# A change to a kernel

A Trainium2 kernel in raw Bass. Each change is traced through the code before it is run; then its result is given, and at the end why.

## The inputs

From the reference program:

~~~python
D_MODEL = 1024
BATCH = 1
SEQ = 256
DEPTH = 2
DEC_BATCH = 8
DEC_SEQ = 8
PAST_LEN = 1024
PAGE_SIZE = 128
HEAD_DIM = 64
N_MIX_HEADS = D_MODEL // HEAD_DIM
A_HEADS = 6
B_HEADS = 5
C_HEADS = N_MIX_HEADS - A_HEADS - B_HEADS
C_DK = 64
C_DV = HEAD_DIM
D_MIX = (A_HEADS + B_HEADS) * HEAD_DIM + C_HEADS * C_DV
D_FF = 2816
MOBA_BLOCK = 256
MOBA_TOPK = 3
MOBA_Q_BLOCK = 16
FOX_Q_BLOCK = 128
HGRN_CHUNK = 64
ROPE_THETA = 10000.0
FOX_BIAS_INIT = 2.0
EPS = 1e-6
NEG_BIG = -1e30
IN_SPLIT_SIZES = (A_HEADS * HEAD_DIM,) * 3 + (B_HEADS * HEAD_DIM,) * 3 + (B_HEADS,) + (C_HEADS * C_DK, C_HEADS * C_DK, C_HEADS * C_DV, C_HEADS * C_DV)
D_IN = sum(IN_SPLIT_SIZES)
kernel_name = 'hymba_moba_fox_hgrn2_macaron_step'
~~~

The reference program's inputs, by name, type and shape:

~~~text
x_prompt: float32 [1, 256, 1024]
x_sample: float32 [8, 8, 1024]
cache_moba_k: float32 [2, 80, 128, 6, 64]
cache_moba_v: float32 [2, 80, 128, 6, 64]
cache_fox_k: float32 [2, 80, 128, 5, 64]
cache_fox_v: float32 [2, 80, 128, 5, 64]
cache_fox_logf: float32 [2, 80, 128, 5]
state_hgrn: float32 [2, 8, 5, 64, 64]
page_table: int32 [8, 8]
norm_ffn1_g: float32 [2, 1024]
ffn1_w_gate: float32 [2, 1024, 2816]
ffn1_w_up: float32 [2, 1024, 2816]
ffn1_w_down: float32 [2, 2816, 1024]
norm_mix_g: float32 [2, 1024]
w_in: float32 [2, 1024, 3397]
fox_f_bias: float32 [2, 5]
hgrn_lb_logits: float32 [2, 320]
hgrn_norm_g: float32 [2, 64]
w_out: float32 [2, 1024, 1024]
norm_ffn2_g: float32 [2, 1024]
ffn2_w_gate: float32 [2, 1024, 2816]
ffn2_w_up: float32 [2, 1024, 2816]
ffn2_w_down: float32 [2, 2816, 1024]
norm_final_g: float32 [1024]
~~~

## The kernel

This version passes the check below. Parts that the changes do not touch are left out, as marked.

~~~python
import itertools
from contextlib import ExitStack
import numpy as np
import concourse.bass as bass
from concourse import mybir
F32 = mybir.dt.float32
F32R = mybir.dt.float32r
I32 = mybir.dt.int32
U32 = mybir.dt.uint32
ALU = mybir.AluOpType
ACT = mybir.ActivationFunctionType
AX = mybir.AxisListType
ds = bass.ds
D, SEQ, DEPTH, DB, DS = 1024, 256, 2, 8, 8
PAST, PAGE = 1024, 128
HD, AH, BH, CH = 64, 6, 5, 5
FF = 2816
NS = DB * DS
# ... lines 19 to 21 left out
NPG = PAST // PAGE
NPOOL = DB * NPG * 5 // 4
BLK = 256
NBLK = PAST // BLK
# ... lines 26 to 28 left out
NH = AH + BH
ROWS = 112
LEVELS = 7
# ... lines 32 to 67 left out
def constants():
# ... lines 69 to 83 left out
    half = HD // 2
    inv = np.power(np.float32(10000.0), -np.arange(half, dtype=np.float32) * np.float32(2.0) / np.float32(HD))
    pos = np.concatenate([np.arange(SEQ), np.tile(PAST + np.arange(DS), DB)]).astype(np.float32)
    ang = (pos[None, :] * inv[i % half, None]).astype(np.float32)
# ... lines 88 to 90 left out
    put("causal", np.concatenate([tri, np.zeros((128, 128)), tri], 1))
    lm = np.zeros((128, LEVELS + 1, 128))
    for l in range(LEVELS):
# ... lines 94 to 96 left out
    lm[:, LEVELS] = np.eye(128)
# ... lines 98 to 115 left out
    put("place", np.tile(2.0 ** np.arange(NBLK), (128, 1)))
# ... lines 117 to 121 left out
BLOCKS = DB * NBLK
def ring_units():
    order = []
    for L in range(DEPTH):
# ... lines 126 to 128 left out
        for i in range(BLOCKS):
            q, n = divmod(i, NBLK)
# ... lines 131 to 134 left out
            if i == LEVEL0:
                order += [(L, "sample", 0)]
            if i == END0:
                order += [(L, "end_keys", tt) for tt in range(3)]
            if i == END0 + 2:
                order += [(L, "prompt_state")]
            if i == END0 + 3:
                order += [(L, "states", j) for j in range(3)]
            if i == END0 + 4:
                order += [(L, "squares", j) for j in range(3)]
# ... lines 145 to 151 stand in the diff
ring_bank = lambda *name: UNIT[name] % RING
def read_by_act(name):
    return name[1] == "squares" or name[1] == "keys" and name[3] != 1 or name[1] == "weights" and name[3] == 0
def ring_reads():
# ... lines 156 to 164 left out
class Chain:
    def __init__(self, eng, sem):
        self.eng, self.sem, self.base, self.n = eng, sem, 0, 0
    def mark(self, ins):
        self.n += 1
        return ins.then_inc(self.sem, 1)
    def catch_up(self):
        self.eng.wait_ge(self.sem, self.base + self.n)
    def link(self, ins):
        self.mark(ins)
# ... lines 175 to 181 left out
def trunk(nc, a, outs):
    ctx = ExitStack()
    with ctx:
        def sb(name, shape, dt=F32, into=ctx):
            return into.enter_context(nc.sbuf_tensor(name, shape, dt))
        def sem(name):
            return ctx.enter_context(nc.semaphore(name))
        X = sb("X", [128, KT_D * NT + 64])
        xt = lambda k: X[:, k * NT:(k + 1) * NT]
        K = sb("K", [128, NC_COLS])
        cst = lambda name: K[:, C[name][0]:C[name][0] + C[name][1]]
# ... lines 193 to 196 left out
        pages = sb("pages", [1, DB * NPG], I32)
        past = sb("past", [128, DEPTH * BH * DB * NPG])
# ... lines 199 to 205 left out
        with ExitStack() as r8:
            key_pages = sb("key_pages", [128, 4, 768], F32, r8)
            weight_rows = sb("weight_rows", [ROWS, PAST], F32, r8)
# ... lines 209 to 238 left out
        new_row_all = sb("new_row_all", [ROWS, DB, NS])
# ... lines 240 to 243 left out
        factors = sb("factors", [ROWS, NBLK + 1])
# ... lines 245 to 248 left out
        past_logf = [b[1 + l][0:DB * NPG, 0:PAGE * BH] for l in range(DEPTH)]
# ... lines 250 to 252 left out
        a_samples = tmp[1][0:NS, :].rearrange("p (h t) -> p h t", h=CH)
# ... lines 254 to 257 left out
        probs = [idle[:, 384 * n:384 * n + 384] for n in range(4)]
# ... lines 259 to 261 left out
        scaled = [tokp[0:ROWS, n // 2, 768 * (n % 2):768 * (n % 2) + 256] for n in range(NBLK)]
        new_scaled = toks[0:ROWS, 0:NS]
        past_of = past[:, :].rearrange("p (l h b g) -> p l b g h", l=DEPTH, h=BH, b=DB)
        newb = weight_rows[0:NS, 0:DB * ROWS].rearrange("p (b c) -> p b c", b=DB)
        spread_values = [x[0:NS, 0:512] for x in (b[0], P[:, T["qc"] * NT:], P[:, T["fc"] * NT:], b[3], b[2])]
        a_blocks = idle[:, 2352:2352 + CH * 256].rearrange("p (h t) -> p h t", h=CH)
        a_cross = idle[:, 0:CH * 128].rearrange("p (h t) -> p h t", h=CH)
        PS = ctx.enter_context(nc.psum_tensor("PS", [128, 8, 512], F32))
# ... lines 270 to 280 left out
        vector_step, scalar_step = sem("vector_step"), sem("scalar_step")
# ... lines 282 to 291 left out
        rot_ready, roped = sem("rot_ready"), sem("roped")
# ... lines 293 to 295 left out
        prompt_scores_ready, prompt_probs_ready, prompt_probs_turned, prompt_probs_copied, prompt_out_ready, prompt_out_copied, prompt_max_ready, prompt_exp_ready, prompt_scores_read = (
            sem(n) for n in ("prompt_scores_ready", "prompt_probs_ready", "prompt_probs_turned", "prompt_probs_copied", "prompt_out_ready", "prompt_out_copied",
                             "prompt_max_ready", "prompt_exp_ready", "prompt_scores_read"))
# ... lines 299 to 306 left out
        v_in = [sem(f"v_in{j}") for j in range(NPG)]
        read_act = [sem(f"read_act{j}") for j in range(RING)]
        read_dve = [sem(f"read_dve{j}") for j in range(RING)]
        was_read = lambda *name: ((read_act if read_by_act(name) else read_dve)[ring_bank(*name)], READS[name])
        pads_cleared, decode_queries_ready, sample_sums_taken = (sem(n) for n in ("pads_cleared", "decode_queries_ready", "sample_sums_taken"))
        forget_turned, new_scores_ready, new_scores_masked, new_scores_turned = (
# ... lines 313 to 318 stand in the diff
            sem(n) for n in ("weights_turned", "values_used", "value_sums_ready", "outputs_scaled", "outputs_turned", "outputs_copied"))
        x_turned, gains_turned, gains_ready, past_logf_turned, past_sums_ready, later_pages_ready = (
            sem(n) for n in ("x_turned", "gains_turned", "gains_ready", "past_logf_turned", "past_sums_ready", "later_pages_ready"))
        past_sums_copied = sem("past_sums_copied")
        out_hi_ready, out_lo_ready = sem("out_hi_ready"), sem("out_lo_ready")
        y_turned, y_copied, f_out = sem("y_turned"), sem("y_copied"), sem("y_out")
        out_tok, out_st = sem("out_tok"), sem("out_state")
# ... lines 326 to 336 left out
        def settle(eng):
            eng.sem_inc(waited, 1)
        @block.sync
        def _(sp):
# ... lines 341 to 374 left out
            for L in range(DEPTH):
# ... lines 376 to 386 left out
                def key_page(q, pg):
                    Q, s = L * DB + q, pg % 4
# ... lines 389 to 408 left out
                for g, (op, os, w) in enumerate((("moba_k_prompt", "moba_k_sample", AW), ("moba_v_prompt", "moba_v_sample", AW),
# ... lines 410 to 412 left out
                    sp.dma_start(pv[:, ds(L * 2, 2), :], tokp[:, 0:2, g * 384:g * 384 + w]).then_inc(out_tok, 16)
                    sp.dma_start(sv[ds(L, 1), :, :].rearrange("l t c -> (l t) c"), toks[0:NS, g * 384:g * 384 + w]).then_inc(out_tok, 16)
                sp.dma_start(outs["fox_logf_prompt"].rearrange("l b (n p) h -> p (l b n) h", p=128)[:, ds(L * 2, 2), :],
                             tokf[:, 0:2, :]).then_inc(out_tok, 16)
                sp.dma_start(outs["fox_logf_sample"].rearrange("l b t h -> l (b t) h")[ds(L, 1), :, :].rearrange("l t h -> (l t) h"),
                             tokf[0:NS, 2, :]).then_inc(out_tok, 16)
                for q in range(DB):
                    for pg in range(4 if q == 0 else 0, NPG):
                        key_page(q, pg)
# ... lines 422 to 445 left out
            sp.wait_ge(out_tok, 10 * 16 * DEPTH)
# ... lines 447 to 450 left out
        def _(pool):
# ... lines 452 to 462 left out
            for L in range(DEPTH):
                def add_past(i):
                    q, n = divmod(i, NBLK)
                    if i < 2:
                        pool.wait_ge(pads_cleared, L + 1)
                    else:
# ... lines 469 to 507 stand in the diff
            def hi(s, use, nk=8):
                act.wait_ge(raw_in[s], (use + 1) * 32)
                act.wait_ge(w_free[s], use + 1)
                act.activation(whi[s][:, 0:nk, :], raw[s][:, 0:nk, :], ACT.Copy).then_inc(hi_done[s], 1)
            def norm(w):
                ch.link(act.activation(junk[:, :], cst("eps"), ACT.Sqrt))
                act.wait_ge(ms_ready, w + 1)
                act.activation(rstd[:, :], PS[:, 7, 0:NT], ACT.Sqrt, bias=cst("eps"), scale=1.0 / D).then_inc(rms_ready, 1)
            def split_x(w, dst, k):
# ... lines 517 to 520 left out
                act.activation(dst[:, k, :], xt(k), ACT.Copy, scale=gains[:, w * 8 + k:w * 8 + k + 1]).then_inc(xh_ready, 1)
# ... lines 522 to 569 left out
            for L in range(DEPTH):
# ... lines 571 to 580 left out
                act.activation(p3(T["qf"]), p3(T["qf"]), ACT.Copy, scale=SCALE).then_inc(qf_scaled, 1)
# ... lines 582 to 584 left out
                act.activation(p3(T["fc"]), p3(T["fc"]), ACT.Sigmoid, scale=-1.0).then_inc(rec_sigmoids_ready, 1)
                act.wait_ge(z_ready, L * 2 + 1)
                act.activation(tmp[2][0:BH, :], tmp[1][0:BH, :], ACT.Exp, scale=-1.0).then_inc(z_exp, 1)
# ... lines 588 to 590 left out
                for j in range(3):
                    act.activation(b[0][:, j * NT:(j + 1) * NT], b[3][:, j * NT:(j + 1) * NT], ACT.Ln,
                                   bias=lbt[:, L, j:j + 1], scale=lbt[:, L, 3 + j:4 + j]).then_inc(rec_logf_ready, 1)
                for n in range(1, 15, 2):
# ... lines 595 to 597 left out
                    act.activation(tok(tt)[0:r, g * 384:(g + 1) * 384], PS[0:r, 4 + n % 4, 0:384], ACT.Copy).then_inc(rows_copied_act, 1)
                def copy_keys(i, u):
# ... lines 600 to 603 left out
                    act.activation(keys_t[i % 2][:, 4 * u:4 * u + 4, :], PS[:, bank, :].rearrange("p (j c) -> p j c", j=4), ACT.Copy).then_inc(read_act[bank], 1)
                def block_exp(i):
                    q, n = divmod(i, NBLK)
                    Q = L * DB + q
                    if i == 0:
                        act.wait_ge(new_scores_turned, L + 1)
# ... lines 610 to 615 stand in the diff
                    if q == 0:
                        act.wait_ge(new_max_ready, L + 1)
                    act.activation(new_row_all[:, q, :], new_row_all[:, q, :], ACT.Exp, bias=minus_max[:, q, NBLK:NBLK + 1],
                                   accum_out=exp_sums[:, q, NBLK:NBLK + 1]).then_inc(new_weights_ready, 1)
                def block_factors(q):
                    Q = L * DB + q
                    act.wait_ge(row_max_ready, Q + 1)
# ... lines 623 to 628 stand in the diff
                    act.wait_ge(weights_turned, 3 * Q + 1)
                    if Q:
                        act.wait_ge(value_sums_ready, Q)
                    act.activation(weight_cols[:, 0:4, :], PS[:, bank, 0:4 * ROWS].rearrange("p (g c) -> p g c", g=4), ACT.Copy).then_inc(read_act[bank], 1)
                def prompt_exp(h):
                    for t in range(2):
                        act.wait_ge(prompt_max_ready, L * 2 * NH + 2 * h + t + 1)
                        c0, c1 = ((0, 128), (128, 384))[t]
                        act.activation(probs[h % 4][:, c0:c1], probs[h % 4][:, c0:c1], ACT.Exp,
                                       bias=prob_stats[:, 4 * (h % 4) + t:4 * (h % 4) + t + 1],
                                       accum_out=prob_stats[:, 16 + 4 * (h % 4) + t:17 + 4 * (h % 4) + t]).then_inc(prompt_exp_ready, 1)
                def copy_probs(n):
                    act.wait_ge(prompt_probs_turned, L * NH + n + 1)
                    if n >= 2:
                        act.wait_ge(prompt_out_ready, L * NH + n - 1)
                    act.activation(probs_t[n % 2], PS[:, 6, 0:384], ACT.Copy).then_inc(prompt_probs_copied, 1)
                def level_exp(l):
                    act.wait_ge(decay_logs_ready, L * 9 + l + 1)
                    h, d3 = 1 << l, b[3 if l % 2 == 0 else 1][:, :].rearrange("p (j t) -> p j t", j=3)
                    v = d3.rearrange("p j (s c) -> p (j s) c", c=2 * h) if l < 3 else d3[:, :, 0:SEQ].rearrange("p j (s c) -> p j s c", c=2 * h)
                    act.activation(v[..., h:2 * h], v[..., h:2 * h], ACT.Exp).then_inc(decays_ready, 1)
                    act.activation(v[..., 0:h], v[..., 0:h], ACT.Exp, scale=-1.0).then_inc(decays_ready, 1)
                def end_exp():
# ... lines 652 to 655 left out
                    act.activation(b[3][:, :], b[3][:, :], ACT.Exp, scale=-1.0).then_inc(decays_ready, 1)
                def copy_cross():
                    act.wait_ge(level_products_ready, L * 9 + 9)
                    act.activation(a_cross[:, 0:2, :], PS[:, 5, 0:256].rearrange("p (h t) -> p h t", h=2), ACT.Copy).then_inc(cross_products_copied, 1)
                    act.activation(a_cross[:, 2:5, :], PS[:, 6, 0:384].rearrange("p (h t) -> p h t", h=3), ACT.Copy).then_inc(cross_products_copied, 1)
# ... lines 661 to 663 left out
                def rec_rstd():
                    for j in range(3):
                        bank = ring_bank(L, "squares", j)
                        act.wait_ge(rec_mean_squares_ready, L * 3 + j + 1)
                        act.activation(b[3][:, j * NT:(j + 1) * NT], PS[:, bank, 0:NT], ACT.Ln, bias=cst("eps"), scale=1.0 / HD).then_inc(read_act[bank], 1)
                    for j in range(3):
                        act.wait_ge(*was_read(L, "squares", j))
                    act.activation(b[3][:, :], b[3][:, :], ACT.Exp, scale=-0.5).then_inc(rec_rstd_ready, 1)
                def prompt_out_hi():
                    act.wait_ge(mixed_ready, L + 1)
                    act.wait_ge(prompt_out_copied, L * 6 + 6)
                    act.activation(oh[:, :, 0:SEQ], mixed[:, :, 0:SEQ], ACT.Copy).then_inc(out_hi_ready, 1)
                copy_keys(0, 0)
                copy_keys(0, 2)
                for i in range(BLOCKS):
                    q, n = divmod(i, NBLK)
                    if i == END0 + 5:
# ... lines 681 to 685 left out
                        block_exp(i - 1)
                    if n == 0 and q >= 1:
                        block_factors(q - 1)
                    if n == 2:
# ... lines 690 to 700 stand in the diff
                    if i == END0 + 3:
                        rec_squares()
                    if i == END0 + 7:
# ... lines 704 to 709 stand in the diff
                act.wait_ge(block_scores_done, (L + 1) * BLOCKS)
                hi(0, L * USES + OFF["wout"], 5)
                act.wait_ge(outputs_copied, (L + 1) * DB)
                act.activation(oh[:, :, SEQ:NT], mixed[:, :, SEQ:NT], ACT.Copy).then_inc(out_hi_ready, 1)
# ... lines 714 to 723 left out
        def _(dve):
# ... lines 725 to 735 left out
            def low(w, k, hs, ls):
                dve.wait_ge(xh_ready, w * KT_D + k + 1)
                dve.scalar_tensor_tensor(ls[:, k, :], xt(k), gains[:, w * 8 + k:w * 8 + k + 1], hs[:, k, :].bitcast(F32),
                                         ALU.mult, ALU.subtract).then_inc(xl_ready, 1)
            def square(k):
                link(dve.tensor_tensor(tmp[2][:, :], xt(k), xt(k), ALU.mult))
                link(dve.tensor_tensor(sqsum[:, :], sqsum[:, :], tmp[2][:, :], ALU.add))
            def accumulate(w, p, scale, s, use, after):
                for j in range(2):
                    k = 2 * p + j
                    tile_done(dve, j, acc_ready, (w - 1) * 4 + p, s, use)
                    dve.scalar_tensor_tensor(xt(k), PS[:, 4 + k % 4, 0:NT], scale, xt(k), ALU.mult, ALU.add).then_inc(acc_used, 1)
# ... lines 748 to 754 left out
            def ffn(f, L, after):
                w0 = L * 3 + 2 * f
                u0 = L * USES + OFF[f"ffn{f + 1}"]
                def gate(i, j):
                    tile_done(dve, j, gate_ready, L * 2 * GU + f * GU + i, 0, u0 + i)
                    dve.tensor_tensor(tmp[j][:, :], PS[:, j, 0:NT], rstd[:, :], ALU.mult).then_inc(gate_scaled, 1)
                def up(i, j):
# ... lines 762 to 764 left out
                    dve.tensor_tensor(tmp[2 + j][:, :], tmp[j][:, :], PS[:, 2 + j, 0:NT], ALU.mult).then_inc(up_used, 1)
# ... lines 766 to 768 left out
                    link(dve.tensor_tensor(tmp[2 + j][:, :], tmp[2 + j][:, :], rstd[:, :], ALU.mult))
                    link(dve.tensor_scalar(hs, t, 1.0, None, ALU.mult))
# ... lines 771 to 777 left out
                if f == 1:
                    dve.wait_ge(out_tok, L * 10 * 16 + 10 * 16)
# ... lines 780 to 806 left out
            for l in range(DEPTH):
                dve.tensor_scalar(page_column[:, 1 + l:2 + l], page_column[:, 0:1], float(l * NPOOL), None, ALU.add).then_inc(page_rows_ready, 1)
# ... lines 809 to 851 left out
            for L in range(DEPTH):
# ... lines 853 to 857 left out
                def projected(i, more):
                    u = L * USES + OFF["win"] + i
                    for c in range(2):
                        for j in range(2):
                            n = 2 * c + j
                            tile_done(dve, j, win_ready, L * 16 + 2 * i + c, c, u)
                            dve.tensor_tensor(P[:, ds(i * (4 * NT) + n * NT, NT)], PS[:, n, 0:NT], rstd[:, :], ALU.mult).then_inc(win_used, 1)
# ... lines 865 to 881 left out
                for n in range(6):
# ... lines 883 to 887 left out
                    dve.tensor_tensor(pt(ROPED[n]), t1[:, :], t2[:, :], ALU.add).then_inc(roped, 1)
                z, e1, e2 = (tmp[j][0:BH, :] for j in range(3))
                link(dve.tensor_scalar(z, pt(T["ff"])[0:BH, :], fb[:, L:L + 1], None, ALU.add))
                dve.scalar_tensor_tensor(e1, z, -1.0, z, ALU.mult, ALU.max).then_inc(z_ready, 1)
                dve.wait_ge(z_exp, L * 2 + 1)
                dve.tensor_scalar(e2, e2, 1.0, None, ALU.add).then_inc(z_ready, 1)
                dve.wait_ge(z_exp, L * 2 + 2)
                link(dve.scalar_tensor_tensor(pt(T["ff"])[0:BH, :], z, 0.0, e1, ALU.min, ALU.subtract))
                dve.tensor_tensor_scan(ncn[:, 0:NT], cst("reset")[0:BH, :], pt(T["ff"])[0:BH, :], 0.0, ALU.mult, ALU.subtract).then_inc(lf_ready, 1)
# ... lines 897 to 907 left out
                half = slice(0, 64), slice(64, 128)
# ... lines 909 to 931 left out
                dve.tensor_tensor(nbv, nbv, PS[0:NS, bank, :].rearrange("p (j b c) -> p j b c", j=4, b=DB), ALU.add).then_inc(read_dve[bank], 1)
# ... lines 933 to 937 left out
                dve.tensor_tensor(nbv, nbv, PS[0:NS, bank, 128:192].rearrange("p (b c) -> p b c", b=DB), ALU.add).then_inc(read_dve[bank], 1)
# ... lines 939 to 945 left out
                dve.tensor_copy(new_row_all[:, :, :], PS[0:ROWS, bank, :].rearrange("p (b c) -> p b c", b=DB)).then_inc(read_dve[bank], 1)
                dve.wait_ge(*was_read(L, "new_turned"))
                link(dve.tensor_reduce(minus_max[:, :, NBLK], new_row_all[:, :, :], AX.X, ALU.max, negate=True))
                give(new_max_ready)
                def block_stats(i):
                    q, n = divmod(i, NBLK)
                    dve.wait_ge(block_scores_done, L * BLOCKS + i + 1)
                    c = PS[0:ROWS, 3 + n % 2, 256 * (n // 2):256 * (n // 2) + 256]
                    ch.mark(dve.tensor_reduce(gate_sums[:, 0, n:n + 1], c[0:64], AX.X, ALU.add))
                    dve.tensor_reduce(minus_max[:, q, n:n + 1], c, AX.X, ALU.max, negate=True).then_inc(block_max_ready, 1)
                def gates(q):
                    dve.wait_ge(block_max_ready, (L * DB + q) * NBLK + NBLK)
                    ch.catch_up()
                    link(dve.tensor_reduce(gate_sums[:, 1, 0:1], gate_sums[:, 0, :], AX.X, ALU.min))
                    link(dve.scalar_tensor_tensor(gate_sums[:, 2, :], gate_sums[:, 0, :], gate_sums[:, 1, 0:1], cst("place")[0:64, :], ALU.is_equal, ALU.mult))
                    link(dve.tensor_reduce(gate_sums[:, 3, 0:1], gate_sums[:, 2, :], AX.X, ALU.max))
                    link(dve.tensor_scalar(gate_bias[0:64, 0:NBLK], gate_sums[:, 2, :], gate_sums[:, 3, 0:1], NEG, ALU.is_equal, ALU.mult))
                    link(dve.tensor_tensor(masked_max[:, :], gate_bias[:, :], minus_max[:, q, :], ALU.subtract))
                    dve.tensor_reduce(row_stats[:, 0:1], masked_max[:, :], AX.X, ALU.max, negate=True).then_inc(row_max_ready, 1)
                def norms(q):
                    dve.wait_ge(factors_ready, L * DB + q + 1)
                    dve.wait_ge(weights_ready, (L * DB + q + 1) * NBLK)
                    dve.wait_ge(new_weights_ready, L * DB + q + 1)
                    link(dve.tensor_tensor(exp_sums[:, q, :], exp_sums[:, q, :], factors[:, :], ALU.mult))
                    link(dve.tensor_reduce(row_stats[:, 1:2], exp_sums[:, q, :], AX.X, ALU.add))
                    link(dve.reciprocal(row_stats[:, 1:2], row_stats[:, 1:2]))
                def copy_weights(q):
                    Q = L * DB + q
                    bank = ring_bank(L, "weights", q, 1)
                    dve.wait_ge(weights_turned, 3 * Q + 2)
                    if Q:
                        dve.wait_ge(value_sums_ready, Q)
                    dve.tensor_copy(weight_cols[:, 4:8, :], PS[:, bank, 0:4 * ROWS].rearrange("p (g c) -> p g c", g=4)).then_inc(read_dve[bank], 1)
                    bank = ring_bank(L, "weights", q, 2)
                    dve.wait_ge(weights_turned, 3 * Q + 3)
                    dve.tensor_copy(weight_cols[0:NS, 8, :], PS[0:NS, bank, 0:ROWS]).then_inc(read_dve[bank], 1)
                def scale_outputs(q):
                    Q = L * DB + q
                    bank = ring_bank(L, "values", q)
                    dve.wait_ge(value_sums_ready, Q + 1)
                    if Q:
                        dve.wait_ge(outputs_turned, Q)
                    dve.tensor_scalar(out_rows, PS[0:ROWS, bank, 0:256], row_stats[:, 1:2], None, ALU.mult).then_inc(read_dve[bank], 1)
                def copy_outputs(q):
# ... lines 990 to 992 left out
                    half = slice(0, 64), slice(64, 128)
                    every = lambda r, c, n, w: PS[r, bank, c:c + n * w].rearrange("p (j c) -> p j c", c=w)[:, :, 0:DS]
                    ch.mark(dve.tensor_copy(mixed[half[0], 1:5, cols], every(half[0], 0, 4, 32)))
                    ch.mark(dve.tensor_copy(mixed[half[1], 1:5, cols], every(half[1], 8, 4, 32)))
                    ch.mark(dve.tensor_copy(mixed[half[0], 0:6:5, cols], every(half[0], ROWS + 16, 2, 64)))
                    dve.tensor_copy(mixed[half[1], 0, cols], PS[half[1], bank, ROWS + 48:ROWS + 56]).then_inc(read_dve[bank], 1)
# ... lines 999 to 1002 left out
                def rec_inputs(h):
                    if h == 2:
                        dve.wait_ge(rec_sigmoids_ready, L * 3 + 3)
                        dve.wait_ge(rec_logf_ready, L * 3 + 3)
                        link(dve.tensor_tensor(q3, q3, V(1), ALU.mult))
                    elif h == 3:
                        link(dve.tensor_tensor(g3, g3, V(2), ALU.mult))
                    elif h in (4, 5, 6):
                        t = pt(T["fc"] + h - 4)
# ... lines 1012 to 1027 stand in the diff
                    dve.tensor_reduce(x[:, 1:2], c[:, 128:384], AX.X, ALU.max, negate=True).then_inc(prompt_max_ready, 1)
                def prompt_norm(n):
                    c = probs[n % 4]
                    x = prob_stats[:, 16 + 4 * (n % 4):16 + 4 * (n % 4) + 2]
                    dve.wait_ge(prompt_exp_ready, L * 2 * NH + 2 * n + 2)
                    link(dve.reciprocal(x, x))
                    dve.tensor_scalar(c[:, 0:128], c[:, 0:128], x[:, 0:1], None, ALU.mult).then_inc(prompt_probs_ready, 1)
                    dve.tensor_scalar(c[:, 128:384], c[:, 128:384], x[:, 1:2], None, ALU.mult).then_inc(prompt_probs_ready, 1)
                def copy_prompt_out(pr):
                    r = slice(0, 128) if pr < 5 else slice(0, 64)
                    dve.wait_ge(prompt_out_ready, L * NH + min(2 * pr + 2, NH))
                    c = 256 * (pr % 2)
                    dve.tensor_copy(mixed[r, pr, 0:SEQ], PS[r, 7, c:c + SEQ]).then_inc(prompt_out_copied, 1)
# ... lines 1041 to 1052 stand in the diff
                    for g in range(3):
                        nh = 2 if g < 2 else 1
                        ch.mark(dve.copy_predicated(
                            a_blocks[:, 2 * g:2 * g + nh, :].rearrange("p h (u t) -> p (h u) t", u=2),
                            lm[:, LEVELS:LEVELS + 1, :].to_broadcast([128, 2 * nh, 128]),
                            PS[:, 5 + g, 0:256 * nh].rearrange("p (h t) -> p h t", t=128)))
                    dve.wait_ge(*was_read(L, "sample", 0))
                    ch.catch_up()
                    give(level_products_taken)
                def take(n):
                    h = 1 << (n - 1)
                    late = lambda x: x.rearrange("p a (s c) -> p a s c", c=2 * h)[:, :, :, h:2 * h]
                    mask = lm[:, n - 1:n, :]
                    dve.wait_ge(level_products_ready, L * 9 + n + 1)
                    settle(dve)
                    for hf, (a0, a1) in enumerate(((0, 2), (2, 5))):
                        m = 2 * (a1 - a0)
                        ch.mark(dve.copy_predicated(
                            late(a_blocks[:, a0:a1, :].rearrange("p h (u t) -> p (h u) t", u=2)),
                            late(mask).to_broadcast([128, m, 64 // h, h]),
                            PS[:, 5 + hf, 0:64 * m].rearrange("p (a s c) -> p a s c", a=m, c=h)))
                        if n < 4:
                            ch.mark(dve.copy_predicated(
                                late(a_samples[:, a0:a1, :]),
                                late(mask[0:NS, :, 0:NS]).to_broadcast([NS, m // 2, 32 // h, h]),
                                PS[0:NS, 5 + hf, 64 * m:80 * m].rearrange("p (a s c) -> p a s c", a=m // 2, c=h)))
                    ch.catch_up()
                    give(level_products_taken)
# ... lines 1081 to 1087 left out
                def level_logs(l):
                    h, (dv, cv, qv, kv, gv) = level_views(l)
                    dve.tensor_tensor(dv, cv, cv[..., h - 1:h].to_broadcast(list(dv.shape)), ALU.subtract).then_inc(decay_logs_ready, 1)
                def level_factors(l):
                    h, (dv, cv, qv, kv, gv) = level_views(l)
                    dve.wait_ge(decays_ready, L * 19 + 2 * l + 2)
                    ch.mark(dve.tensor_tensor(gv[..., h:2 * h], dv[..., h:2 * h], qv[..., h:2 * h], ALU.mult))
                    ch.mark(dve.tensor_tensor(gv[..., 0:h], dv[..., 0:h], kv[..., 0:h], ALU.mult))
                    ch.catch_up()
                    give(level_factors_ready)
                def end_logs():
                    link(dve.tensor_tensor(V(3)[:, :, 0:SEQ], V(2)[:, :, 0:SEQ], V(2)[:, :, SEQ - 1:SEQ].to_broadcast([128, 3, SEQ]), ALU.subtract))
                    for j in range(3):
                        v = lambda x: x[:, j, SEQ:NT].rearrange("p (b t) -> p b t", t=DS)
                        link(dve.tensor_tensor(v(V(3)), v(V(2)), v(V(2))[:, :, DS - 1:DS].to_broadcast([128, DB, DS]), ALU.subtract))
                    give(decay_logs_ready)
                def end_keys():
                    dve.wait_ge(decays_ready, L * 19 + 17)
                    link(dve.tensor_tensor(q_decayed[:, :, :], q_decayed[:, :, :], q3[:, :, SEQ:NT], ALU.mult))
                    dve.wait_ge(decays_ready, L * 19 + 19)
                    link(dve.tensor_tensor(V(1), V(3), k3, ALU.mult))
# ... lines 1109 to 1115 left out
                def spread():
                    dve.wait_ge(level_products_ready, L * 9 + 9)
                    for e in range(CH):
                        dve.tensor_tensor(spread_values[e].rearrange("p (b e) -> p b e", b=DB),
                                          toks[0:NS, 4 * 384 + HCOL[e]:4 * 384 + HCOL[e] + 64].rearrange("p (o e) -> p o e", o=1).to_broadcast([NS, DB, 64]),
                                          cst("seqof")[0:NS, :].rearrange("p (b o) -> p b o", o=1).to_broadcast([NS, DB, 64]),
                                          ALU.mult).then_inc(spread_values_ready, 1)
                def copy_prompt_state():
                    bank = ring_bank(L, "prompt_state")
                    dve.wait_ge(prompt_state_ready, L + 1)
                    ch.mark(dve.tensor_copy(prompt_state[:, 0:2, :], PS[:, bank, 0:128].rearrange("p (j e) -> p j e", j=2)))
# ... lines 1127 to 1131 left out
                    for j in range(3):
                        r, n = (slice(0, 128), 128) if j < 2 else (slice(64, 128), 64)
                        ch.mark(dve.tensor_tensor(states[r, j, :, :], states[r, j, :, :],
                                                  state_decay[r, j, :].rearrange("p (b o) -> p b o", o=1).to_broadcast([n, DB, 64]), ALU.mult))
                    ch.catch_up()
                def sample_states():
                    for j in range(3):
# ... lines 1139 to 1141 left out
                        dve.tensor_tensor(states[r, j, :, :], states[r, j, :, :], PS[r, bank, :].rearrange("p (b e) -> p b e", b=DB), ALU.add).then_inc(read_dve[bank], 1)
# ... lines 1143 to 1145 left out
                def rec_outputs():
                    dve.wait_ge(rec_rstd_ready, L + 1)
                    for j in range(3):
                        ch.mark(dve.scalar_tensor_tensor(V(4)[:, j, :], PS[:, 5 + j, 0:NT], gh[:, L:L + 1], V(3)[:, j, :], ALU.mult, ALU.mult))
                    ch.catch_up()
                    ch.mark(dve.tensor_tensor(mixed[:, 6:8, :], V(4)[:, 0:2, :], g3[:, 0:2, :], ALU.mult))
                    dve.tensor_tensor(mixed[64:128, 5, :], V(4)[64:128, 2, :], g3[64:128, 2, :], ALU.mult).then_inc(rec_out_done, 1)
# ... lines 1153 to 1155 left out
                def prompt_out_lo():
                    dve.wait_ge(out_hi_ready, L * 2 + 1)
                    dve.tensor_tensor(ol[:, :, 0:SEQ], mixed[:, :, 0:SEQ], oh[:, :, 0:SEQ].bitcast(F32), ALU.subtract).then_inc(out_lo_ready, 1)
                for i in range(BLOCKS):
# ... lines 1160 to 1173 stand in the diff
                        copy_prompt_state()
                    if i == END0 + 4:
# ... lines 1176 to 1214 stand in the diff
                scale_outputs(q)
                copy_outputs(q)
                lo(0, L * USES + OFF["wout"], 5)
                dve.wait_ge(out_hi_ready, L * 2 + 2)
                dve.tensor_tensor(ol[:, :, SEQ:NT], mixed[:, :, SEQ:NT], oh[:, :, SEQ:NT].bitcast(F32), ALU.subtract).then_inc(out_lo_ready, 1)
                link(dve.memset(sqsum[:, :], 0.0))
                settle(dve)
# ... lines 1222 to 1230 left out
            for k in range(KT_D):
                ins = dve.scalar_tensor_tensor(xt(k), xt(k), gains[:, DEPTH * 24 + k:DEPTH * 24 + k + 1], rstd[:, :], ALU.mult, ALU.mult)
# ... lines 1233 to 1239 left out
        def _(te):
            ident = cst("ident")
# ... lines 1242 to 1252 left out
            def norm(w):
                te.wait_ge(sqsum_ready, w + 1)
                te.matmul(PS[:, 7, 0:NT], cst("ones"), sqsum[:, :], start=True, stop=True).then_inc(ms_ready, 1)
            def chunk(s, use):
                te.wait_ge(split_done[s], use + 2)
            def ffn(f, L):
                w = L * 3 + 2 * f
                x = (xh, xl)
                settle(te)
# ... lines 1262 to 1274 left out
                settle(te)
# ... lines 1276 to 1313 left out
            def sum_past():
                te.wait_ge(later_pages_ready, 1)
                for l in range(DEPTH):
                    te.matmul(PS[:, 6 + l, 0:320], cst("later"), tok(0)[:, l * 320:(l + 1) * 320], start=True, stop=False)
                    te.matmul(PS[:, 6 + l, 0:320], cst("ones"), tok(1)[:, l * 320:(l + 1) * 320], start=False, stop=True).then_inc(past_sums_ready, 1)
            te.wait_ge(tables_in, 16)
            for L in range(DEPTH):
# ... lines 1321 to 1340 left out
                for n in range(6):
                    if n >= 2:
                        te.wait_ge(roped, L * 6 + n - 1)
                    te.matmul(PS[:, 4 + n % 2, 0:NT], cst("perm"), pt(ROPED[n]), start=True, stop=True).then_inc(rot_ready, 1)
                te.wait_ge(roped, L * 6 + 6)
# ... lines 1346 to 1374 left out
                def turn_keys(i, u):
                    q, n = divmod(i, NBLK)
                    bank = ring(L, "keys", i, u)
                    for j in range(4):
                        a_, pr = divmod(4 * u + j, 6)
                        pg = 2 * n + a_
                        if j == 0 or pr == 0:
                            te.wait_ge(k_in[pg % 4], ((L * DB + q) * 2 + pg // 4) * 32 + 32)
# ... lines 1383 to 1393 left out
                def block_scores(i):
                    q, n = divmod(i, NBLK)
                    Q = L * DB + q
                    for u in range(3):
                        te.wait_ge(*was_read(L, "keys", i, u))
                    if L * BLOCKS + i >= 2:
                        te.wait_ge(weights_ready, L * BLOCKS + i - 1)
# ... lines 1401 to 1407 left out
                def turn_weights(q):
                    Q = L * DB + q
                    for u in range(2):
                        te.wait_ge(weights_scaled, 5 * Q + 2 * u + 2)
# ... lines 1412 to 1415 left out
                        last.then_inc(weights_turned, 1)
                    te.wait_ge(weights_scaled, 5 * Q + 5)
                    bank = ring(L, "weights", q, 2)
                    te.transpose(PS[0:NS, bank, 0:ROWS], new_scaled, ident[0:ROWS, 0:ROWS]).then_inc(weights_turned, 1)
                def values(q):
                    Q = L * DB + q
# ... lines 1422 to 1425 left out
                    for pg in range(NPG):
                        te.wait_ge(v_in[pg], Q * 32 + 32)
# ... lines 1428 to 1444 left out
                def prompt_scores(h):
# ... lines 1446 to 1448 left out
                    if h:
                        te.wait_ge(prompt_scores_read, L * NH + h)
# ... lines 1451 to 1457 left out
                def turn_probs(n):
                    te.wait_ge(prompt_probs_ready, L * 2 * NH + 2 * n + 2)
                    if n:
                        te.wait_ge(prompt_probs_copied, L * NH + n)
                    for t in range(3):
                        last = te.transpose(PS[:, 6, 128 * t:128 * t + 128], probs[n % 4][:, 128 * t:128 * t + 128], ident)
                    last.then_inc(prompt_probs_turned, 1)
                def prompt_out(n):
                    pr, hf = divmod(n, 2)
                    te.wait_ge(prompt_probs_copied, L * NH + n + 1)
                    if pr and hf == 0:
                        te.wait_ge(prompt_out_copied, L * 6 + pr)
                    settle(te)
                    g, c0 = (1, 64 * n) if n < AH else (3, 64 * (n - AH))
                    c = 256 * (pr % 2)
                    out = PS[64 * hf:64 * hf + 64, 7, c:c + SEQ]
                    te.matmul(out, tok(0)[:, g * 384 + c0:g * 384 + c0 + 64], probs_t[n % 2][:, 0:256], start=True, stop=True)
                    te.matmul(out[:, 128:256], tok(1)[:, g * 384 + c0:g * 384 + c0 + 64], probs_t[n % 2][:, 256:384], start=False, stop=True,
                              skip_group_check=True).then_inc(prompt_out_ready, 1)
# ... lines 1477 to 1526 left out
                def rec_own_sums():
                    te.wait_ge(level_products_taken, L * 8 + 8)
                    te.wait_ge(cross_products_copied, L * 2 + 2)
                    settle(te)
                    for j in range(3):
                        pair = [(PS[64 * hf:64 * hf + 64, 5 + j, :], ORD.index(h), 4 * 384 + 128 * j + 64 * hf) for jj, hf, h in VH if jj == j]
                        for o, at, c in pair:
                            te.matmul(o[:, 0:128], tok(0)[:, c:c + 64], a_blocks[:, at, 0:128], start=True, stop=True)
                        for o, at, c in pair:
                            te.matmul(o[:, 128:256], tok(0)[:, c:c + 64], a_cross[:, at, :], start=True, stop=False)
                        for o, at, c in pair:
                            te.matmul(o[:, 128:256], tok(1)[:, c:c + 64], a_blocks[:, at, 128:256], start=False, stop=True)
                        for o, at, c in pair:
                            last = te.matmul(o[:, 256:320], toks[0:NS, c:c + 64], a_samples[:, at, :], start=True, stop=False, skip_group_check=True)
                    last.then_inc(rec_own_sums_done, 1)
                def rec_state_sums():
                    te.wait_ge(states_in, L * 48 + 48)
                    te.wait_ge(rec_own_sums_done, L + 1)
                    settle(te)
# ... lines 1546 to 1571 left out
                def mean_squares():
                    te.wait_ge(rec_squares_ready, L + 1)
                    for j in range(3):
                        bank = ring(L, "squares", j)
                        te.matmul(PS[:, bank, 0:NT], cst("blk"), V_(4, j), start=True, stop=True).then_inc(rec_mean_squares_ready, 1)
# ... lines 1577 to 1579 left out
                settle(te)
                for i in range(BLOCKS):
                    q, n = divmod(i, NBLK)
# ... lines 1583 to 1587 left out
                        turn_weights(q - 1)
                    if n == 2 and q >= 1:
                        values(q - 1)
                    if n == 3 and q >= 1:
# ... lines 1592 to 1601 stand in the diff
                        turn_end_keys()
                    if i == END0 + 1:
                        rec_own_sums()
                    if i == END0 + 2:
                        rec_state_sums()
                        prompt_states()
                    if i == END0 + 3:
                        state_products()
                    if i == END0 + 4:
# ... lines 1611 to 1615 left out
                settle(te)
# ... lines 1617 to 1664 left out
~~~

## The check

Each version is built for the chip and then run in the instruction-level simulator with its race detector on. The run must end, and the outputs must be finite and agree with the reference within bounds. A version can fail by a data race, a semaphore race, a deadlock, NaN or inf, wrong values, a read of memory that it has not written, or a refusal by the build. The simulator fills memory that was never written with NaN and refuses most reads of bytes that still belong to an earlier tile.

## Change 1, to the kernel above

~~~diff
--- before.py
+++ after.py
@@ -145,7 +145,7 @@
         q = DB - 1
         order += [(L, "weights", q, u) for u in range(3)] + [(L, "values", q), (L, "out", q)]
     return order
-LEVEL0 = 14
+LEVEL0 = 15
 END0 = LEVEL0 + 9
 RING = 3
 UNIT = {name: n for n, name in enumerate(ring_units())}
@@ -313,6 +313,7 @@
             sem(n) for n in ("forget_turned", "new_scores_ready", "new_scores_masked", "new_scores_turned"))
         keys_turned, block_scores_done, block_max_ready, row_max_ready, weights_ready = (
             sem(n) for n in ("keys_turned", "block_scores_done", "block_max_ready", "row_max_ready", "weights_ready"))
+        products_cleared = sem("products_cleared")
         past_in, new_max_ready, new_weights_ready, factors_ready, weights_scaled = (
             sem(n) for n in ("past_in", "new_max_ready", "new_weights_ready", "factors_ready", "weights_scaled"))
         weights_turned, values_used, value_sums_ready, outputs_scaled, outputs_turned, outputs_copied = (
@@ -469,39 +470,28 @@
                         pool.wait_ge(keys_turned, 3 * (L * BLOCKS + i - 1))
                     pg = 2 * (n % 2)
                     pool.tensor_copy(key_pages[:, pg:pg + 2, AW + BW:AW + BW + BH], past_of[:, L, q, 2 * n:2 * n + 2, :]).then_inc(past_in, 1)
-                def load_values(q):
-                    for pg in range(NPG):
+                def load_values(q, half):
+                    for pg in range(4 * half, 4 * half + 4):
                         pool.wait_ge(values_used, (L * DB + q) * NPG + pg + 1)
                         page = pool.value_load(pages[0:1, q * NPG + pg:q * NPG + pg + 1], min_val=0, max_val=NPOOL - 1)
                         pool.dma_start(value_pages[:, pg, 0:AW], vmv[:, ds(page + L * NPOOL, 1), :].rearrange("p a c -> p (a c)")).then_inc(v_in[pg], 16)
                         pool.dma_start(value_pages[:, pg, AW:AW + BW], vfv[:, ds(page + L * NPOOL, 1), :].rearrange("p a c -> p (a c)")).then_inc(v_in[pg], 16)
-                def scale_weights(q):
-                    Q = L * DB + q
-                    if q == 0:
-                        pool.wait_ge(out_tok, (L + 1) * 160)
-                    pool.wait_ge(factors_ready, Q + 1)
-                    pool.wait_ge(weights_ready, (Q + 1) * NBLK)
-                    if Q:
-                        pool.wait_ge(weights_turned, 3 * Q)
-                    for n in range(NBLK):
-                        pool.tensor_scalar(scaled[n], weight_rows[:, 256 * n:256 * n + 256], factors[:, n:n + 1], None, ALU.mult).then_inc(weights_scaled, 1)
-                    pool.wait_ge(new_weights_ready, Q + 1)
-                    pool.tensor_scalar(new_scaled, new_row_all[:, q, :], factors[:, NBLK:NBLK + 1], None, ALU.mult).then_inc(weights_scaled, 1)
                 pool.wait_ge(win_used, L * 32 + 36)
                 settle(pool)
                 add_past(0)
                 add_past(1)
-                load_values(0)
+                load_values(0, 0)
+                load_values(0, 1)
+                pool.memset(a_blocks[:, :, :], 0.0).then_inc(products_cleared, 1)
+                pool.wait_ge(roped, L * 6 + 6)
+                pool.memset(a_samples[:, :, :], 0.0).then_inc(products_cleared, 1)
                 add_past(2)
                 for i in range(BLOCKS):
                     q, n = divmod(i, NBLK)
                     if i + 3 < BLOCKS:
                         add_past(i + 3)
-                    if n == 0 and q >= 1:
-                        scale_weights(q - 1)
-                    if n == 2 and q >= 1:
-                        load_values(q)
-                scale_weights(DB - 1)
+                    if n >= 2 and q >= 1:
+                        load_values(q, n - 2)
         @block.scalar
         def _(act):
             ch = Chain(act, scalar_step)
@@ -610,6 +600,7 @@
                     act.wait_ge(block_max_ready, Q * NBLK + n + 1)
                     if Q:
                         act.wait_ge(weights_scaled, 5 * (Q - 1) + n + 1)
+                        settle(act)
                     act.activation(weight_rows[:, 256 * n:256 * n + 256], PS[0:ROWS, 3 + n % 2, 256 * (n // 2):256 * (n // 2) + 256], ACT.Exp,
                                    bias=minus_max[:, q, n:n + 1], accum_out=exp_sums[:, q, n:n + 1]).then_inc(weights_ready, 1)
                 def new_exp(q):
@@ -623,6 +614,17 @@
                     if Q:
                         act.wait_ge(weights_scaled, 5 * Q)
                     act.activation(factors[:, :], masked_max[:, :], ACT.Exp, bias=row_stats[:, 0:1]).then_inc(factors_ready, 1)
+                    if q == 0:
+                        act.wait_ge(out_tok, (L + 1) * 160)
+                    if Q:
+                        act.wait_ge(weights_turned, 3 * Q)
+                    act.wait_ge(weights_ready, (Q + 1) * NBLK)
+                    act.wait_ge(new_weights_ready, Q + 1)
+                    act.wait_ge(factors_ready, Q + 1)
+                    settle(act)
+                    for n in range(NBLK):
+                        act.activation(scaled[n], weight_rows[:, 256 * n:256 * n + 256], ACT.Copy, scale=factors[:, n:n + 1]).then_inc(weights_scaled, 1)
+                    act.activation(new_scaled, new_row_all[:, q, :], ACT.Copy, scale=factors[:, NBLK:NBLK + 1]).then_inc(weights_scaled, 1)
                 def copy_weights(q):
                     Q = L * DB + q
                     bank = ring_bank(L, "weights", q, 0)
@@ -690,11 +692,9 @@
                         new_exp(q)
                     if 1 <= i <= NH:
                         prompt_exp(i - 1)
-                    if 3 <= i <= NH + 2:
-                        copy_probs(i - 3)
-                    if LEVEL0 <= i <= LEVEL0 + LEVELS:
-                        level_exp(i - LEVEL0)
-                    if i == END0 - 1:
+                    if LEVEL0 - 1 <= i <= LEVEL0 + LEVELS - 1:
+                        level_exp(i - LEVEL0 + 1)
+                    if i == END0 - 2:
                         end_exp()
                     if i == END0:
                         copy_cross()
@@ -704,6 +704,8 @@
                         prompt_out_hi()
                     if n == 1 and q >= 1:
                         copy_weights(q - 1)
+                    if 3 <= i <= NH + 2:
+                        copy_probs(i - 3)
                 block_exp(BLOCKS - 1)
                 block_factors(DB - 1)
                 copy_weights(DB - 1)
@@ -1012,16 +1014,15 @@
                         ch.mark(dve.tensor_scalar(t, t, lbt[:, L, h - 1:h], None, ALU.mult))
                         ch.mark(dve.tensor_tensor_scan(V(2)[:, h - 4, :], cst("reset"), V(0)[:, h - 4, :], 0.0, ALU.mult, ALU.add))
                     elif h == 7:
-                        ch.mark(dve.memset(a_blocks[:, :, :], 0.0))
-                        ch.mark(dve.memset(a_samples[:, :, :], 0.0))
                         ch.catch_up()
                         give(rec_qk_ready)
-                def prompt_max(h):
-                    c = probs[h % 4]
+                def prompt_mask(h):
                     dve.wait_ge(prompt_scores_ready, L * NH + h + 1)
                     if h >= 4:
                         dve.wait_ge(prompt_probs_turned, L * NH + h - 3)
-                    dve.tensor_tensor(c, PS[:, 5, 0:384], cst("causal"), ALU.add).then_inc(prompt_scores_read, 1)
+                    dve.tensor_tensor(probs[h % 4], PS[:, 5, 0:384], cst("causal"), ALU.add).then_inc(prompt_scores_read, 1)
+                def prompt_max(h):
+                    c = probs[h % 4]
                     dve.wait_ge(prompt_scores_read, L * NH + h + 1)
                     x = prob_stats[:, 4 * (h % 4):4 * (h % 4) + 2]
                     dve.tensor_reduce(x[:, 0:1], c[:, 0:128], AX.X, ALU.max, negate=True).then_inc(prompt_max_ready, 1)
@@ -1041,12 +1042,15 @@
                 lm = cst("lmask").rearrange("p (l t) -> p l t", l=LEVELS + 1).bitcast(I32)
                 def take_samples():
                     dve.wait_ge(level_products_ready, L * 9 + 1)
+                    dve.wait_ge(products_cleared, L * 2 + 2)
                     settle(dve)
                     bank = ring_bank(L, "sample", 0)
                     dve.copy_predicated(
                         a_samples[:, 0:2, :], lm[0:NS, LEVELS:LEVELS + 1, 0:NS].to_broadcast([NS, 2, NS]),
                         PS[0:NS, bank, 0:2 * NS].rearrange("p (h t) -> p h t", t=NS)).then_inc(read_dve[bank], 1)
                 def take_diagonal():
+                    dve.wait_ge(products_cleared, L * 2 + 2)
+                    settle(dve)
                     ch.mark(dve.copy_predicated(
                         a_samples[:, 2:5, :], lm[0:NS, LEVELS:LEVELS + 1, 0:NS].to_broadcast([NS, 3, NS]),
                         PS[0:NS, 7, 256:256 + 3 * NS].rearrange("p (h t) -> p h t", t=NS)))
@@ -1160,14 +1164,19 @@
                     q, n = divmod(i, NBLK)
                     if i >= 1:
                         block_stats(i - 1)
+                    if 1 <= i <= NH:
+                        prompt_mask(i - 1)
                     if n == 0 and q >= 1:
                         gates(q - 1)
+                    if i == LEVEL0 + 1:
+                        take_samples()
+                        take_diagonal()
+                    if LEVEL0 + 2 <= i <= LEVEL0 + 8:
+                        take(i - LEVEL0 - 1)
                     if n == 3 and q >= 1:
                         scale_outputs(q - 1)
                     if n == 0 and q >= 2:
                         copy_outputs(q - 2)
-                    if i == LEVEL0 + 1:
-                        take_samples()
                     if i == END0 + 1:
                         copy_end_keys()
                     if i == END0 + 3:
@@ -1176,39 +1185,34 @@
                         sample_states()
                     if i + 1 < BLOCKS:
                         copy_keys(i + 1, 1)
+                    if i in (6, 8, 10, 12, 14, 15):
+                        copy_prompt_out((6, 8, 10, 12, 14, 15).index(i))
+                    if 1 <= i <= NH:
+                        prompt_max(i - 1)
                     if n == 1 and q >= 1:
                         norms(q - 1)
+                    if 2 <= i <= NH + 1:
+                        prompt_norm(i - 2)
                     if 2 <= i <= 7:
                         rec_inputs(i)
-                    if 2 <= i <= NH + 1:
-                        prompt_norm(i - 2)
-                    if 1 <= i <= NH:
-                        prompt_max(i - 1)
-                    if i in (5, 7, 9, 11, 13, 14):
-                        copy_prompt_out((5, 7, 9, 11, 13, 14).index(i))
-                    if LEVEL0 + 1 <= i <= LEVEL0 + 8:
-                        if i == LEVEL0 + 1:
-                            take_diagonal()
-                        else:
-                            take(i - LEVEL0 - 1)
-                        level_factors(i - LEVEL0 - 1)
-                    if LEVEL0 <= i <= LEVEL0 + LEVELS:
-                        level_logs(i - LEVEL0)
+                    if LEVEL0 <= i <= LEVEL0 + 7:
+                        level_factors(i - LEVEL0)
+                    if LEVEL0 - 1 <= i <= LEVEL0 + LEVELS - 1:
+                        level_logs(i - LEVEL0 + 1)
+                    if i == END0 - 2:
+                        end_logs()
                     if i == END0 - 1:
-                        end_logs()
-                    if i == END0:
                         end_keys()
                     if i == END0 + 1:
                         spread()
                     if i == END0 + 6:
                         rec_outputs()
-                    if i == END0 + 8:
-                        prompt_out_lo()
                     if n == 1 and q >= 1:
                         copy_weights(q - 1)
                 q = DB - 1
                 block_stats(BLOCKS - 1)
                 gates(q)
+                prompt_out_lo()
                 copy_outputs(q - 1)
                 norms(q)
                 copy_weights(q)
@@ -1592,10 +1596,10 @@
                         turn_outputs(q - 1)
                     if i < NH:
                         prompt_scores(i)
-                    if 2 <= i <= NH + 1:
-                        turn_probs(i - 2)
                     if 3 <= i <= NH + 2:
-                        prompt_out(i - 3)
+                        turn_probs(i - 3)
+                    if 4 <= i <= NH + 3:
+                        prompt_out(i - 4)
                     if LEVEL0 <= i <= LEVEL0 + 8:
                         products(i - LEVEL0)
                     if i == END0:
~~~

### Trace

1. Hunks in order:
- `LEVEL0` goes from 14 to 15, so `END0` goes from 23 to 24. The ring units "sample", "end_keys", "prompt_state", "states" and "squares" shift with it.
- New semaphore `products_cleared`.
- Pool: `load_values` is split in halves. `scale_weights` is removed. Two memsets are added, on `a_blocks` (idle[:, 2352:3632]) and `a_samples` (tmp[1][0:64]).
- ACT `block_exp` gains a settle. `block_factors` now does the five scalings into `scaled` and `new_scaled`.
- ACT `level_exp` and `end_exp` move relative to `LEVEL0`, and `copy_probs` moves to the end of the trip.
- DVE: the memsets leave `rec_inputs(7)`, and `prompt_mask` is split from `prompt_max`. The takes get the new wait and run earlier, as do `level_factors`, `end_logs` and `end_keys`. `copy_prompt_out` shifts by one trip, and `prompt_out_lo` goes after the loop.
- PE: `turn_probs` and `prompt_out` run one trip later.

2. Removed Pool waits. `scale_weights` had out_tok (L+1)*160, factors_ready Q+1, weights_ready (Q+1)*4, weights_turned 3Q and new_weights_ready Q+1. All five are in the new `block_factors`. The fill is `ACT.Copy` with scale=`factors[:, n:n+1]`, a [112,1] pointer operand from SBUF, legal on ScalarE. `factors` is written by the same engine just before, and `act.wait_ge(factors_ready, Q + 1)` covers that read.

3. Does ACT block on itself? For q=0 at i=4, weights_ready 4 comes from block_exp(0..3), the last at i=4 above. new_weights_ready 1 comes from new_exp(0) at i=2. For Q=1 at i=8, weights_turned 3 comes from PE turn_weights(0) near i=5, whose weights_scaled 5 was given at ACT i=4. block_exp(4) runs at ACT i=5 and waits for weights_scaled 1, given at i=4. The last trip, block_factors(7), waits for weights_turned 21, from turn_weights(6) in trip 29. No cycle there.

4. Do `scaled` writes hit the V rows that `prompt_out` still reads? `scaled[n]` takes columns 0:256 and 768:1024 of tokp. `prompt_out` reads g=1 (384:768) and g=3 (from 1152). These are disjoint.

5. Prompt pipeline. Head 0: scores PE 0, mask and max DVE 1, exp ACT 1, norm DVE 2, turn PE 3, copy ACT 3, out PE 4. Head 4: `prompt_mask(4)` at DVE 5 waits for turned 1, from PE 3. Head 10: turn at PE 13, out at PE 14. Copies: pair 0 needs outs 0 and 1 (PE 5) and runs at DVE 6. prompt_out(2) at PE 6 waits for copied 1, from DVE 6, which needs only PE 5 output and the key turns ahead. Pair 5 is copied at DVE 15. PE bank 7 is next used by products(0) at PE 15; its wait is in left-out lines, with the same relative order as before (14 and 14). `copy_probs(n)` needs prompt_out_ready n-1, from PE n+2.

6. `prompt_max` reads `probs` after `wait_ge(prompt_scores_read, L*NH+h+1)`, so the split keeps the read-after-write wait.

7. Levels. level_logs(0) DVE 14, level_exp(0) ACT 14, level_factors(0) DVE 15 waiting for decays 2, products(1) PE 16. Take(1) is at DVE 17, after products(1). The last ones: level_logs(7) DVE 21, level_factors(7) DVE 22, end_logs DVE 22 (ninth decay_logs), end_exp ACT 22, end_keys DVE 23, products(8) PE 23. Semaphore counts 9 and 19 remain.

8. Can level_factors(l) overwrite factors that PE still reads? Previously take(l), which waits for ready l+1, stood ahead of level_factors(l). Now only take(l-1) does, so products(l), reading factors l-1, may be running. Safe only if `gv` alternates. `level_views` is left out, so this is undecided. `d3` alternates between b[3] and b[1], which does not settle `gv`.

9. Ring: `take_samples` at DVE 16 stands before `copy_keys(17, 1)`, so the sample bank is freed before keys that may want it. The sample read waits for level_products_ready 1, from PE 15. It closes.

10. `products_cleared`: two increments per layer from one engine, and the takes wait for L*2+2, which requires both. `rec_own_sums` follows the takes through level_products_taken. The count is sound, and both destinations are SBUF, legal for GpSimd.

11. Who else uses those bytes before the memset? `a_samples` is `tmp[1][0:NS, :]`. Pool waits for `roped, L*6+6`. But DVE, after the sixth `roped` increment, runs `z, e1, e2 = (tmp[j][0:BH, :] for j in range(3))` and writes `e1`, which is tmp[1][0:5]. ACT then reads `tmp[1][0:BH, :]` with `ACT.Exp`, and the later `link(dve.scalar_tensor_tensor(pt(T["ff"])[0:BH, :], z, 0.0, e1, ...))` reads e1 again. All three come after roped reaches 6. The old memset sat in DVE order at h=7, behind all of this.

12. Is Pool held back by something else? Its waits ahead are win_used L*32+36 (projection), pads_cleared L+1 through add_past, and values_used. Nothing names lf_ready or z_ready. Where pads_cleared is given is left out: if after the z stage, the order holds by accident, but then the roped wait would be redundant. On the printed lines, tmp[1][0:5] has a Pool write unordered against a DVE write, an ACT access and a DVE read. The a_blocks memset follows win_used; the other users of idle 2352:3632 are left out.

13. `prompt_out_lo` after the loop waits for out_hi_ready L*2+1, given at ACT END0+7 = 31. No deadlock.

14. Weighing: schedules and counts hold. The strongest fault is the Pool memset of tmp[1] after roped while the forget-gate stage uses e1; a detector would report it as an unordered write in layer 0. The `gv` reuse, if single-buffered, would also be a race. The remaining doubt is a hidden pads_cleared position. The forecast is a data race.

Verdict before the run: it fails with a data race (chance of passing: 42 in 100).

### Result

The version failed with a data race.

~~~text
RaceCondition: Single-core race (core 0)
WRITE(tmp1) without proper synchronization with prior op READ(tmp1) which is DVE instruction #305, but this WRITE is only synchronized with DVE instructions through #301.
Prior Instruction I-8364 : DVE TensorScalarPtr wait:S[z_ln]>=2 out=[dt.float32@P_set+6720:[[10304, 5], [1, 320]]] in=[dt.float32@tmp0_set:[[320, 5], [1, 320]], 0, dt.float32@tmp1_set:[[320, 5], [1, 320]]] op0=AluOpType.min reverse0=False op1=AluOpType.subtract reverse1=False apply_transpose=False is_tensor_scalar_addr=False is_scalar_tensor_tensor=True is_tensor_tensor_scan=False negate_second_output=False  update:S[vector_step]++1
Current Instruction I-3440 :  PL Memset wait:S[roped]>=6 out=[dt.float32@tmp1_set:[[320, 64], [1, 320]]] mode=Const constant=0  update:S[products_cleared]++1
~~~

## Trying a fix

Steps 11 and 12 found this fault. The message's Memset I-3440, waiting `roped` >= 6, writes `tmp1` while I-8364, DVE #305, reads `e1`; Pool is ordered only through #301. The repair needs a DVE signal after #305: `new_max_ready`, whose `L + 1` count ACT already uses.

~~~diff
--- before.py
+++ after.py
@@ -484,5 +484,5 @@
                 load_values(0, 1)
                 pool.memset(a_blocks[:, :, :], 0.0).then_inc(products_cleared, 1)
-                pool.wait_ge(roped, L * 6 + 6)
+                pool.wait_ge(new_max_ready, L + 1)
                 pool.memset(a_samples[:, :, :], 0.0).then_inc(products_cleared, 1)
                 add_past(2)
~~~

`new_max_ready` is given after `e1` is last read and before the DVE loop, so the memset follows the forget-gate stage. Its increments come from one engine in order, and ACT waits for the same count. The new wait holds back `add_past(2)`; a deadlock needs the new scores to depend on that call, which is unlikely because DVE copies block 2's keys later. The factor buffers of step 8 and the early `a_blocks` memset remain the larger doubts. Chance of passing: 66 in 100.

The patched version passed the check.

The run confirms that `new_max_ready` orders the read of `e1` before the `a_samples` clear and that Pool's longer wait does not deadlock; the patched version was not run on a chip. The patch cures the fault but adds more order than needed: the clear and `add_past(2)` now also wait for the new scores. `lf_ready`, raised just after the read, is a nearer signal, though its count over a layer is not fully printed. That `e1` has no later use before `new_max_ready` rests on left-out lines and on the passing run. The forecast's doubts about the factor buffers and the `a_blocks` clear brought no failure.

## Why change 1 failed

The rule is in the Trainium skill's overview: engines run independently, and an unsynchronised access to shared memory is a real hazard. In the kernel before change 1 the clear stood on DVE in `rec_inputs(7)`, behind the linked read in DVE's own order.

On a chip, an early memset could zero `e1` and falsify the log-forget values, or a late `e1` write could leave values in a cleared tile; not run.

The trace in hindsight. The forecast was right, and step 11 decided it. Step 1's "run earlier" is false by trip number: with `LEVEL0` at 15 each take runs one trip later than before, though earlier within its trip, and `level_factors`, `end_logs` and `end_keys` keep their trips. Step 3 has one false phrase, "The last trip, block_factors(7)": `block_factors(DB - 1)` stands after the loop, which leaves its wait for 21 unchanged. Step 12's open doubt is settled: `pads_cleared` did not cover the read. Step 8 rested on the left-out `level_views`. The patched version keeps that reorder of `take` and `level_factors` and the detector accepted it; the chip question stays open. Steps 5 and 12 also leaned on left-out conditions or waits.

To carry over. When a clear of a reused scratch buffer moves to another engine, list every use of those bytes that follows the increment it waits on; a wait for one stage does not cover scratch uses after it, on the old engine or any other, unless something else orders them.
